# A change to a kernel

A Trainium2 kernel in raw Bass. Each change is traced through the code before it is run; then its result is given, and at the end why.

## The inputs

From the reference program:

~~~python
D_MODEL = 1024
BATCH = 1
SEQ = 256
DEPTH = 2
FOX_HEADS = 4
FOX_HEAD_DIM = 64
MOBA_HEADS = 4
MOBA_HEAD_DIM = 64
MOBA_BLOCK = 256
MOBA_TOPK = 3
MOBA_Q_CHUNK = 32
MLA_HEADS = 8
MLA_NOPE_DIM = 64
MLA_ROPE_DIM = 32
MLA_V_DIM = 64
MLA_Q_RANK = 256
MLA_KV_RANK = 128
ROPE_THETA = 10000.0
T5_BUCKETS = 32
T5_MAX_DISTANCE = 128
Q_BLOCK = 128
D_FF = -(-8 * D_MODEL // (3 * 256)) * 256
RMS_EPS = 1e-6
FOX_W = FOX_HEADS * FOX_HEAD_DIM
MOBA_W = MOBA_HEADS * MOBA_HEAD_DIM
MLA_W = MLA_HEADS * MLA_V_DIM
MIX_WIDTH = FOX_W + MOBA_W + MLA_W
IN_SIZES = (FOX_W, FOX_W, FOX_W, FOX_HEADS, MOBA_W, MOBA_W, MOBA_W, MLA_Q_RANK, MLA_KV_RANK, MLA_ROPE_DIM)
IN_WIDTH = 3 * FOX_W + FOX_HEADS + 3 * MOBA_W + MLA_Q_RANK + MLA_KV_RANK + MLA_ROPE_DIM
DEPTH_2 = 4
CHUNK = 64
N_MIXERS = 3
NORM_EPS = 1e-6
N_SUBLAYER_NORMS = 6
HG_EXPAND = 128
HG_HEADS = D_MODEL // HG_EXPAND
HG_F_DIM = HG_HEADS * HG_EXPAND
HG_V_DIM = D_MODEL // HG_HEADS
HG_BLOCK = 16
HG_MID = HG_BLOCK // 2
def setup_inputs(seed=0):
    out = dict(first_inputs(seed))
    for name, value in second_inputs(seed + 1).items():
        if name != "x":
            out[name + "_2"] = value
    return out
def setup_inputs(seed=0):
    import zlib
    import numpy as np
    out = dict(_drawn_inputs(seed))
    spreads = {}
    factors = {}
    for name, (base, spread) in spreads.items():
        noise = np.random.default_rng([zlib.crc32(name.encode()), seed]).standard_normal(out[name].shape)
        drawn = base * np.exp(spread * noise) if base else spread * noise
        out[name] = __import__('jax').numpy.asarray(drawn.astype(out[name].dtype))
    for name, factor in factors.items():
        out[name] = (out[name] * factor).astype(out[name].dtype)
    return out
~~~

## The kernel

This version passes the check below. Parts that the changes do not touch are left out, as marked.

~~~python
from contextlib import ExitStack, contextmanager
import numpy as np
import concourse.bass as bass
from concourse import mybir
F32 = mybir.dt.float32
F32R = mybir.dt.float32r
U32 = mybir.dt.uint32
ALU = mybir.AluOpType
ACT = mybir.ActivationFunctionType
AXX = mybir.AxisListType.X
P = 128
S = 256
NT = S // P
D = 1024
KD = D // P
# ... lines 16 to 30 left out
HB = 16
NHB = P // HB
ADA_W = 2 * D
T5_W = 384
POOL_WINDOWS = (2, 4, 8, 16)
# ... lines 36 to 42 stand in the diff
FFN_JOBS = ({"E1": SCALE_JOBS[0:1], "A1": GATE_JOBS[0:1], "E2": GATE_JOBS[1:2], "A2": [GATE_JOBS[2], SCALE_JOBS[1]], "E3": GATE_JOBS[3:4],
             "A3": [(0, 0), SCALE_JOBS[2]], "E4": [(0, 1), (0, 2)], "A4": [(0, 3)], "E5": [(0, 4)], "A5": [(0, 5), SCALE_JOBS[3]],
             "E6": [(0, 6), (0, 7)], "A6": [(1, 0)], "E7": [(1, 1)], "A7": [(1, 2)], "E8": [(1, 3)], "A8": [(1, 4)], "E9": [(1, 5)], "A9": [(1, 6)],
             "E10": [(1, 7)]},
            {"A1": GATE_JOBS[0:1], "A2": GATE_JOBS[1:2], "A3": GATE_JOBS[2:3], "A4": GATE_JOBS[3:4]})
# ... lines 48 to 51 left out
HEADS = [("fox", h) for h in range(4)] + [("mla", h) for h in range(8)] + [("moba", h) for h in range(4)]
SUM_ROWS = (64, 0, 96, 32)
GROUPS = {"fox": (0, 0, 256), "moba": (1, 256, 512), "mla": (2, 512, 1024)}
# ... lines 55 to 93 left out
class Steps:
# ... lines 95 to 99 left out
    def step(self, name, sem=None, by=1):
        sem = sem or self.own
        key = sem.name
        self.count[key] = self.count.get(key, 0) + by
        if name:
            self.table[name] = (sem, self.count[key], tuple(i for i, _, _ in self.loops))
        return by
    def alias(self, other, name):
        self.table[other] = self.table[name]
    def sem_of(self, name):
        return self.table[name][0] if name in self.table else self.own
    def at(self, name, back=0):
        if name not in self.table:
            return 1
        sem, value, where = self.table[name]
        mine = {i: reg for i, reg, _ in self.loops}
        for i in where:
            if i not in mine:
                value += (self.trips[i] - 1) * self.per.get((i, sem.name), 0)
        if back:
            value -= back * self.per.get((self.loops[-1][0], sem.name), 0)
        for i in where:
            if i in mine:
                value = mine[i] * self.per.get((i, sem.name), 0) + value
        return value
# ... lines 125 to 134 left out
        before, r, n = dict(self.count), self.r, self.n
# ... lines 136 to 145 left out
def program(nc, A, out, table, per, trips):
    ctx = ExitStack()
    with ctx:
# ... lines 149 to 152 left out
        tmp = sb("tmp", [P, D])
# ... lines 154 to 165 left out
        post = [sb(f"post{i}", [P, D]) for i in range(2)]
        rows = sb("rows", [P, P])
        col = sb("col", [P, 278])
        M = sb("M", [P, 19932])
        at = [0]
        def m(shape):
            n = int(np.prod(shape))
            v = M[:, at[0]:at[0] + n]
            at[0] += n
            assert at[0] <= M.shape[1], at[0]
# ... lines 176 to 180 left out
        C_MIXA, C_MIXB, C_FFNA, C_FFNB = 40, 48, 56, 64
        C_SUB = 72
        C_LB, C_GN, C_SUBLN, C_PSCALE, C_LBV, C_OML, C_SUBS, C_BIAS, C_PART = 168, 200, 202, 203, 212, 228, 244, 246, 262
        B = [ctx.enter_context(nc.psum_tensor(f"B{i}", [P, 512], F32)) for i in range(4)]
        Yt = ctx.enter_context(nc.psum_tensor("Y", [P, NT, D], F32))
        B += [Yt[:, i // 2, (i % 2) * 512:(i % 2) * 512 + 512] for i in range(4)]
        B = [b[:, :] for b in B]
# ... lines 188 to 190 left out
        vector_step, gpsimd_step = sem("vector_step"), sem("gpsimd_step")
# ... lines 192 to 211 left out
        acc = m([ADA_W])
# ... lines 213 to 237 left out
        at[0] = 0
# ... lines 239 to 246 left out
        ends, sums = m([4, NHB + 1]), m([4, NHB + 1])
# ... lines 248 to 255 left out
        at[0] = 0
# ... lines 257 to 270 left out
        at[0] = 0
# ... lines 272 to 288 left out
        def gains(p):
# ... lines 290 to 334 left out
        def _(sp):
# ... lines 336 to 355 left out
            def ffn(p, wgu, wdn):
                def jobs(place):
                    for n, (what, i) in enumerate(jobs_of(p).get(place, ()), job_number(p, place, 0) or 0):
# ... lines 359 to 361 left out
                        if n == 0 or p == "F1":
                            sp.wait_ge(vector_step, st.at(f"M{p[1]}.x1"))
# ... lines 364 to 456 left out
            sp.wait_ge(output_stored, st.at("out1"))
        @block.tensor
        def _(pe):
# ... lines 460 to 648 left out
            def ffn(p, after=lambda c: None):
# ... lines 650 to 681 left out
                for c in range(2):
                    for t in range(NT):
                        mm = pe.transpose(B[6][:, c * S + t * P:c * S + t * P + P],
                                          tmp[:, 2 * S + t * CH + c * P:2 * S + t * CH + c * P + P], ident[:, :])
# ... lines 686 to 707 left out
            def mixer1(l):
                p = f"M{l}"
# ... lines 710 to 713 left out
                def at(e):
                    st.r = first + MIX_LOADS[l].index(e)
# ... lines 716 to 749 left out
                def scores(j):
# ... lines 751 to 757 left out
                    if kind == "mla" and h % 2 == 0:
# ... lines 759 to 763 left out
                    for t in range(NT):
                        o, qs, w = tiles_of(B[j % 2], t), slice(t * P, t * P + P), (t + 1) * P
                        if kind == "fox":
                            mm = pe.matmul(o, qf[:, h, qs], kf[:, h, 0:w], start=True, stop=True)
                        elif kind == "moba":
# ... lines 769 to 779 left out
                def values(j):
# ... lines 781 to 786 left out
                    v, c = (vc, h) if kind == "mla" else (vfm, h + 4 * (kind == "moba"))
# ... lines 788 to 816 left out
                def dense(s):
# ... lines 818 to 836 left out
                        turn_latents(s // 2 - 1)
                    elif s == 10:
                        pe.wait_ge(vector_step, st.at(f"{p}.k_m.ev"))
                        turn_group("fox")
                    elif s == 11:
# ... lines 842 to 860 stand in the diff
                        scores(s)
                    if 2 <= s < 18:
                        turn(s - 2)
                    if s >= 3:
# ... lines 865 to 880 stand in the diff
            def sum_rows(name, src, banks):
                for c, b in enumerate(banks):
                    mm = pe.matmul(B[b], ones[:, :], src[:, c * 512:c * 512 + 512], start=True, stop=True)
                mm.then_inc(tensor_step, st.step(name))
            def sum_columns(name, src, o, by=ones[:, :], which=None):
                for k in range(src.shape[1] // P) if which is None else which:
                    mm = pe.matmul(o[:, k:k + P], src[:, k * P:k * P + P], by, start=True, stop=True)
                mm.then_inc(tensor_step, st.step(name))
            def hgrn(p):
                def stationary_unit(u, e, c):
                    if c:
                        pe.wait_ge(st.sem_of(f"{p}.{e}{c - 1}.ev"), st.at(f"{p}.{e}{c - 1}.ev"))
                    stationary(B[u], f"{p}.{e}{c}")
                def moving_unit(u, e, c, halfway=None):
                    if c:
                        pe.wait_ge(st.sem_of(f"{p}.{e}{c - 1}.ev"), st.at(f"{p}.{e}{c - 1}.ev"))
                    moving([[(B[u][:, t * CH:t * CH + CH], CH)] for t in range(NT)], f"{p}.{e}{c}", CH, h_hi, h_lo, KD, CH, halfway)
                def scores(c):
                    bi, bx, bs = (0, 2, 3) if c == 3 else (4, 6, 7)
                    pe.wait_ge(vector_step, st.at(f"{p}.qk{c}"))
                    if c == 3:
                        for e in "qfvg":
                            pe.wait_ge(st.sem_of(f"{p}.{e}3.ev"), st.at(f"{p}.{e}3.ev"))
# ... lines 904 to 906 left out
                    for h in range(2):
                        for t in range(NT):
                            ts = slice(t * P, t * P + P)
                            mm = pe.matmul(B[bi][:, (2 * h + t) * P:(2 * h + t) * P + P], k_r[c % 2][:, h, ts],
                                           q_r[c % 2][:, h, ts], start=True, stop=True)
# ... lines 912 to 986 left out
            def diff(p):
                units = {}
                def half(e, c):
                    b = B[{"q2": 1, "q3": 1, "q1": 1, "q0": 2, "k1": 2, "k2": 2, "k3": 2}.get(e, 0)]
                    if c == 0:
# ... lines 992 to 994 left out
                        if before:
                            pe.wait_ge(st.sem_of(f"{p}.{before}.ev"), st.at(f"{p}.{before}.ev"))
# ... lines 997 to 1121 left out
            def bias_rows():
# ... lines 1123 to 1127 left out
                mm.then_inc(tensor_step, st.step("t5.rows"))
            def columns(name, n, b, src):
                pe.wait_ge(st.sem_of(f"{name}.loaded"), st.at(f"{name}.loaded"))
# ... lines 1131 to 1154 left out
            def between_chunks(c):
# ... lines 1156 to 1161 left out
                elif c == 4:
                    pe.wait_ge(scalar_step, st.at("W.col"))
                    pe.wait_ge(job_summed, st.at("F0.acc2"))
                    sum_rows("F0.rows2", acc[:, D:2 * D], (2, 3))
                elif c == 8:
                    pe.wait_ge(vector_step, st.at("F0.post"))
# ... lines 1168 to 1171 left out
            def gate_of_last(c):
                if c == 6:
                    pe.wait_ge(job_summed, st.at("F1.acc2"))
# ... lines 1175 to 1180 left out
            pe.wait_ge(vector_step, st.at("F1.post"))
# ... lines 1182 to 1186 left out
        def _(act):
# ... lines 1188 to 1200 left out
            def boundary(post, p, prev=None, lead=0):
                if unscaled(p):
                    act.wait_ge(st.sem_of(f"{post}.y0"), st.at(f"{post}.y0"))
# ... lines 1204 to 1206 left out
                    act.wait_ge(st.sem_of(f"{post}.y1"), st.at(f"{post}.y1"))
# ... lines 1208 to 1215 left out
                if modulated(p):
                    act.wait_ge(st.sem_of(f"{post}.y0"), st.at(f"{post}.y0"))
# ... lines 1218 to 1220 left out
                    act.wait_ge(st.sem_of(f"{post}.y1"), st.at(f"{post}.y1"))
# ... lines 1222 to 1230 left out
                for t in range(NT):
                    if post:
                        act.wait_ge(st.sem_of(f"{post}.y{t}"), st.at(f"{post}.y{t}"))
# ... lines 1234 to 1254 left out
            def to_h(p, t, a=None, b=None):
                a, b = gains(p) if a is None else (a, b)
# ... lines 1257 to 1265 left out
            def ffn(p, lead, after=lambda c: None):
                def move_low(p, tag, which, banks):
                    for c in range(2):
                        mm = copy(low_part[:, c * S:c * S + S], B[banks[c]][:, S:2 * S])
                    mm.then_inc(scalar_step, st.step(f"{p}.{tag}.{which}_low"))
                def body(tag, prev, before=True):
# ... lines 1272 to 1275 left out
                    if folded(p) and before:
                        move_low(p, tag, "gate", GATE_BANKS)
                        act.wait_ge(vector_step, st.at(f"{p}.{tag}.scaled"))
                        act.activation(tmp[:, 0:2 * S], gate_scaled, ACT.Silu).then_inc(scalar_step, st.step(f"{p}.{tag}.silu"))
                    elif folded(p):
                        act.wait_ge(gpsimd_step, st.at(f"{p}.rs"))
                        for t in range(NT):
                            mm = act.activation(tmp[:, t * S:t * S + S], B[0][:, t * S:t * S + S], ACT.Silu, scale=stat[:, 2, t:t + 1])
                        mm.then_inc(scalar_step, st.step(f"{p}.{tag}.silu"))
                    else:
                        act.activation(tmp[:, 0:2 * S], B[0], ACT.Silu).then_inc(scalar_step, st.step(f"{p}.{tag}.silu"))
# ... lines 1287 to 1298 left out
                    act.activation(a_hi[:, 0:2, :].rearrange("p a b -> p (a b)"), tmp[:, 2 * S:4 * S] if before else B[6], ACT.Copy)\
# ... lines 1300 to 1316 left out
                act.activation(tmp[:, 0:2 * S], gate_scaled if folded(p) else B[0], ACT.Silu).then_inc(scalar_step, st.step(f"{p}.last.silu"))
                hi(2 * D)
                act.wait_ge(vector_step, st.at(f"{p}.last.mul"))
                act.activation(h_hi[:, 0:2, :], shape3(tmp[:, 2 * S:4 * S], 2), ACT.Copy)\
# ... lines 1321 to 1330 left out
            def mixer1(l):
                p = f"M{l}"
# ... lines 1333 to 1413 left out
                for s in range(19):
# ... lines 1415 to 1420 left out
                        act.wait_ge(unit_multiplied, st.at(f"{p}.v_m"))
                        copy(vfm[:, :, CH:2 * CH], shape3(B[4], 2)).then_inc(scalar_step, st.step(f"{p}.v_m.ev"))
                    if 2 <= s < 18:
                        move_turned(s - 2)
                    if s < 16:
# ... lines 1426 to 1432 stand in the diff
                    elif s == 7:
# ... lines 1434 to 1439 stand in the diff
                group_to_h("mla")
                group_squares("moba", 3)
                hi_of("out1")
                group_to_h("moba")
                st.r = first + len(MIX_LOADS[l])
                hi(LEAD)
            def hgrn(p):
# ... lines 1447 to 1472 left out
                def decays(c):
# ... lines 1474 to 1484 left out
                    act.activation(start_fall, sums[:, 1:4:2, 0:NHB], ACT.Exp).then_inc(scalar_step, st.step(f"{p}.e{c}"))
# ... lines 1486 to 1522 left out
            def diff(p):
# ... lines 1524 to 1542 left out
                def squares(u):
# ... lines 1544 to 1547 left out
                    act.activation(tmp[:, 0:2 * S], B[3], ACT.Square).then_inc(scalar_step, st.step(f"{p}.osq{u}"))
# ... lines 1549 to 1583 left out
            def pooling(p):
# ... lines 1585 to 1605 left out
                for g in POOL_ORDER:
                    act.wait_ge(st.sem_of(f"{p}o.tr{g}"), st.at(f"{p}o.tr{g}"))
# ... lines 1608 to 1628 left out
            act.wait_ge(tensor_step, st.at("t5.rows"))
# ... lines 1630 to 1671 left out
        def _(dve):
# ... lines 1673 to 1692 left out
            def ts(o, i, a, b, op0=ALU.mult, op1=ALU.add):
                return dve.tensor_scalar(o, i, a, b, op0, op1) if b is not None else \
                    dve.tensor_scalar(o, i, a, None, op0)
            def tt(o, a, b, op):
                return dve.tensor_tensor(o, a, b, op)
# ... lines 1698 to 1704 left out
            def boundary(done, p, n=0, factor=1.0, lead=0):
                def post_norm(t):
                    dve.wait_ge(scalar_step, st.at(f"{done}.psq{t}"))
                    dve.wait_ge(st.sem_of(f"{done}.post"), st.at(f"{done}.post"))
# ... lines 1709 to 1715 left out
                def post_norm_halves(t):
                    dve.wait_ge(scalar_step, st.at(f"{done}.psq{t}"))
                    dve.wait_ge(st.sem_of(f"{done}.post"), st.at(f"{done}.post"))
# ... lines 1719 to 1755 left out
            def to_h(p, t, a=None, b=None):
                a, b = gains(p) if a is None else (a, b)
                for g in range(KD // part_of(p)):
                    to_h_part(p, t, g, a, b)
            def to_h_part(p, t, g, a=None, b=None):
                    a, b = gains(p) if a is None else (a, b)
# ... lines 1762 to 1766 left out
                    elif b:
                        for k in range(n * g, n * g + n):
                            ts(tmp[:, k * P:k * P + P], part(k), a(k), b(k))
                        dve.drain()
                    for k in range(n * g, n * g + n):
# ... lines 1772 to 1774 left out
                        elif b:
                            i = dve.tensor_tensor(o, tmp[:, k * P:k * P + P], h, ALU.subtract)
# ... lines 1777 to 1779 left out
            def ffn(p, lead, after=lambda c: None):
                def jobs(place):
                    for n, (what, i) in enumerate(jobs_of(p).get(place, ()), job_number(p, place, 0) or 0):
# ... lines 1783 to 1786 left out
                        if what in ("gate", "scale"):
                            o, tag = (acc[:, D:2 * D], f"{p}.even{i}") if what == "gate" else (acc_scale, f"M1.scale_even{i}")
                            if i == 0 and what == "scale":
                                dve.wait_ge(bias_loaded, st.at("M1.bias_scale"))
                            elif i == 0:
                                dve.wait_ge(bias_loaded, st.at(f"M{p[1]}.bias2"))
# ... lines 1793 to 1795 left out
                            dve.scalar_tensor_tensor(o, v[:, D:2 * D], col[:, C_C + 2 * i + 1:C_C + 2 * i + 2], o, ALU.mult, ALU.add)\
                                .then_inc(job_summed, st.step(f"{p}.acc2" if what == "gate" else "M1.acc_scale", job_summed))
                        else:
                            o = acc if what else acc_next
                            if i == 0:
                                dve.wait_ge(bias_loaded, st.at("M1.bias1" if what else "M1.bias_scale"))
                            dve.scalar_tensor_tensor(o, v, col[:, C_C + i:C_C + i + 1], o, ALU.mult, ALU.add)\
                                .then_inc(job_summed, st.step(f"M1.acc{what}", job_summed))
                def join(tag, which, banks):
                    dve.wait_ge(scalar_step, st.at(f"{p}.{tag}.{which}_low"))
                    for c in range(2):
                        s = slice(c * S, c * S + S)
                        i = tt(gate_scaled[:, s], B[banks[c]][:, 0:S], low_part[:, s], ALU.add)
# ... lines 1809 to 1820 left out
                def body(tag, prev, before=True, c=0):
# ... lines 1822 to 1832 left out
                    tt(tmp[:, 2 * S:4 * S], tmp[:, 0:2 * S], gate_scaled if wide(p, tag) else B[1], ALU.mult)\
# ... lines 1834 to 1839 left out
                    tt(flat(a_lo[:, 0:2, :]), tmp[:, 2 * S:4 * S] if before else B[6], flat(a_hi[:, 0:2, :].bitcast(F32)), ALU.subtract)\
# ... lines 1841 to 1860 left out
                tt(tmp[:, 2 * S:4 * S], tmp[:, 0:2 * S], B[1], ALU.mult)\
                    .then_inc(vector_step, st.step(f"{p}.last.mul"))
                dve.wait_ge(scalar_step, st.at(f"{p}.last.ahi"))
                tt(h_lo[:, 0:2, :], shape3(tmp[:, 2 * S:4 * S], 2), h_hi[:, 0:2, :].bitcast(F32), ALU.subtract)\
# ... lines 1865 to 1874 left out
            def mac(p, third, k, o):
# ... lines 1876 to 1879 left out
                dve.scalar_tensor_tensor(o, raw[st.r % RING][:, 0:ADA_W], col[:, C_C + k:C_C + k + 1], o,
                                                 ALU.mult, ALU.add).then_inc(unit_split, st.step(f"{p}.acc{third}", unit_split))
                st.r += 1
            def first_mac(k):
# ... lines 1884 to 1886 left out
                i = dve.scalar_tensor_tensor(acc, v, c, acc, ALU.mult, ALU.add) if k else ts(acc, v, c, None)
                i.then_inc(unit_split, st.step("M0.ring", unit_split))
                st.r += 1
            def early_mac(i):
# ... lines 1891 to 1897 left out
                if i < len(EARLY_SUMMED) - 1:
                    dve.scalar_tensor_tensor(acc, v, c, acc, ALU.mult, ALU.add).then_inc(early_summed, 1)
                else:
                    for g in range(2):
                        o = half_columns(acc, g)
# ... lines 1903 to 1917 left out
            def first_modulation(l):
                dve.wait_ge(scalar_step, st.at(f"L{l}.col"))
                dve.wait_ge(tensor_step, st.at(f"M{l}.cols0"))
                ts(col[:, C_MIXB:C_MIXB + KD], B[3][:, 0:KD], 1.0, None)
                dve.scalar_tensor_tensor(col[:, C_MIXA:C_MIXA + KD], B[3][:, KD:2 * KD], 1.0, col[:, C_MIX:C_MIX + KD],
                                         ALU.add, ALU.mult).then_inc(vector_step, st.step(f"M{l}.ada0"))
            def ffn_scale(p, cols, o):
# ... lines 1925 to 1935 stand in the diff
                first = st.r - 2
                def at(e):
                    st.r = first + MIX_LOADS[l].index(e)
                def lo_of(e):
                    at(e)
                    lo(2 * D if e[:3] == "out" else MIX_COLUMNS.get(e, KD * CH))
                def mac_of(i):
                    if l == 0:
                        at(f"m{i}")
                        mac(p, 1, i, acc)
                def scale_of(i):
                    if l == 0:
# ... lines 1948 to 1950 left out
                        dve.scalar_tensor_tensor(tmp[:, :], v[:, 0:D], col[:, C_C + 2 * i:C_C + 2 * i + 1], tmp[:, :], ALU.mult, ALU.add)\
                            .then_inc(vector_step, st.step(f"M0.even{i}"))
                        dve.wait_ge(vector_step, st.at(f"M0.even{i}"))
                        dve.scalar_tensor_tensor(tmp[:, :], v[:, D:2 * D], col[:, C_C + 2 * i + 1:C_C + 2 * i + 2], tmp[:, :], ALU.mult, ALU.add)\
                            .then_inc(vector_step, st.step(f"M0.scale{i}"))
                        if i == 3:
                            st.alias("M0.acc2", "M0.scale3")
                heads = lambda dst, b, name: (
                    ts(dst[0:HD, 0:4:2, :], shape3(b[0:HD, :], 2), 1.0, None),
                    ts(dst[HD:P, 1:4:2, :], shape3(b[HD:P, :], 2), 1.0, None).then_inc(vector_step, st.step(name)))
                lo_of("v_f")
                mac_of(0)
                lo_of("q_f")
                scale_of(0)
                dve.wait_ge(gpsimd_step, st.at(f"{p}.rsl"))
                for t in range(NT):
                    ts(lat[:, t, 0:CH], lat[:, t, 0:CH], stat[:, 2, 2 * t:2 * t + 1], None)
                    ts(lat[:, t, CH:CH + P], lat[:, t, CH:CH + P], stat[:, 2, 2 * t + 1:2 * t + 2], None).then_inc(vector_step, st.step(f"{p}.latn{t}"))
                mac_of(1)
                lo_of("uq")
# ... lines 1971 to 1976 left out
                lo_of("ukv0")
                scale_of(1)
                lo_of("k_f")
# ... lines 1980 to 1982 left out
                ts(qlat[:, 1, :, :].rearrange("p h d -> p (h d)")[:, 0:512], B[3], 1.0, None).then_inc(vector_step, st.step(f"{p}.uq.ev1"))
                mac_of(2)
                lo_of("ukv1")
                def up_latents(c):
                    dve.wait_ge(unit_multiplied, st.at(f"{p}.ukv{c}"))
                    for t in range(NT):
                        v = B[[(0, 4), (5, 1)][c][t]].rearrange("p (h d) -> p h d", h=4)
                        ts(klat[:, t, 4 * c:4 * c + 4, 0:HD], v[:, :, 0:HD], 1.0, None)
                        ts(vc[:, t, c * CH:c * CH + CH].rearrange("p (h d) -> p h d", h=4), v[:, :, HD:P], 1.0, None).then_inc(vector_step, st.step(f"{p}.ukv{c}.ev"))
                up_latents(0)
                lo_of("q_m")
# ... lines 1994 to 1998 left out
                def maxima(j):
# ... lines 2000 to 2003 left out
                    for t in range(NT):
                        w, s = (t + 1) * P, 2 * j + t
                        bias = t5_bias[:, h, S - w:S] if kind == "moba" else causal[:, S - w:S]
                        st.apart()
                        i = dve.tensor_tensor_reduce(tiles_of(ssb[:, j % 3, :], t), tiles_of(B[j % 2], t), bias,
                                                     -(MLA_QK ** -0.5) if kind == "mla" else -1.0, BIG,
                                                     ALU.add, ALU.min, stats[:, 0, s:s + 1])
                    i.then_inc(vector_step, st.step(f"{p}.m{j}"))
                def move_keys(g):
                    dve.wait_ge(tensor_step, st.at(f"{p}.ctk{g}"))
                    ts(kcT[0:MLA_QK, 2 * g:2 * g + 2, :], shape3(B[7][0:MLA_QK, :], 2), 1.0, None).then_inc(vector_step, st.step(f"{p}.ck{g}"))
# ... lines 2015 to 2023 left out
                def normed(kind):
                    n, a, b = GROUPS[kind]
                    dve.wait_ge(gpsimd_step, st.at(f"{p}.ors.{kind}"))
                    for t in range(NT):
                        ts(osb[:, t, a:b], osb[:, t, a:b], stat[:, 2, 3 * t + n:3 * t + n + 1], None).then_inc(vector_step, st.step(f"{p}.on.{kind}"))
                def group_to_h(kind):
                    n, a, b = GROUPS[kind]
                    dve.wait_ge(scalar_step, st.at(f"{p}.ohh.{kind}"))
                    for k in range(a // P, b // P):
# ... lines 2033 to 2038 stand in the diff
                    if s == 0:
                        lo_of("k_m")
                    elif s == 1:
                        scale_of(2)
                    elif s == 2:
                        lo_of("v_m")
                        scale_of(3)
                    elif s == 3:
                        move_keys(0)
                        mac_of(3)
# ... lines 2049 to 2083 stand in the diff
                group_to_h("mla")
# ... lines 2085 to 2090 stand in the diff
                layer = int(p[0]) // 3
                nexts = iter([KD * CH] * 14 + [2 * D] * 2)
                def follow():
                    lo(next(nexts))
                def forget(c):
# ... lines 2096 to 2102 left out
                    for h in range(2):
                        k = 2 * c + h + 8 * layer
                        ts(hf[:, h, :], hf[:, h, :], col[:, C_OML + k:C_OML + k + 1], col[:, C_LBV + k:C_LBV + k + 1]).then_inc(vector_step, st.step(f"{p}.f{c}.{h}"))
                    dve.wait_ge(vector_step, st.at(f"{p}.f{c}.1"))
                    ts(flat(hk), flat(hf), -1.0, 1.0).then_inc(vector_step, st.step(f"{p}.k{c}"))
                    follow()
                def sums_of(c):
# ... lines 2110 to 2116 left out
                    ts(ends[:, :, 1:NHB + 1], flat(hb)[:, HB - 1:2 * S:HB].rearrange("p (a b) -> p a b", a=4), 1.0, None)\
# ... lines 2118 to 2120 left out
                    dve.tensor_tensor_scan(flat(sums), tile_mask, flat(ends), 0.0, ALU.mult, ALU.add)\
                        .then_inc(vector_step, st.step(f"{p}.sums{c}"))
                    dve.wait_ge(vector_step, st.at(f"{p}.sums{c}"))
                    grid = [P, 4, NHB, NHB]
                    after = sums[:, :, 1:NHB + 1]
# ... lines 2126 to 2129 left out
                    ts(flat(gaps), flat(gaps), 0.0, None, ALU.min).then_inc(vector_step, st.step(f"{p}.dl{c}"))
# ... lines 2131 to 2162 left out
                def state(c):
# ... lines 2164 to 2166 left out
                    ts(flat(S0), B[3 if c == 3 else 7][:, 2 * P:4 * P], 1.0, None).then_inc(vector_step, st.step(f"{p}.S0{c}"))
                def heads_of(c):
                    return ho[:, :, c * CH:c * CH + CH].rearrange("p t (h d) -> p t h d", h=2)
                def gated(c):
# ... lines 2171 to 2175 left out
                    ts(hstat[:, 4:8], hstat[:, 0:4], 1.0 / P, EPS).then_inc(vector_step, st.step(f"{p}.oms{c}"))
# ... lines 2177 to 2223 left out
            def diff(p):
                dve.wait_ge(vectors_loaded, st.at(f"{p}.const"))
                for h in range(DIFF_H):
                    ts(dbias[:, h, :], cdist, -(2.0 ** (-8.0 * (h + 1) / DIFF_H)), None)
# ... lines 2228 to 2249 left out
                ts(col[:, C_SUBS:C_SUBS + 1], col[:, C_SUBLN:C_SUBLN + 1], 1.0 - lam_init, None)
                dve.drain()
                ts(lam2[:, 5:6], lam2[:, 4:5], -lam_init, None, ALU.add)
# ... lines 2253 to 2263 left out
                def combine(j):
# ... lines 2265 to 2271 left out
                    ts(dt1[:, j % 2, 0:w], dp[:, (i + 1) % 4, 0:w], dstat[:, 2, i + 1:i + 2], lam2[:, 5:6],
# ... lines 2273 to 2276 left out
                def sums(u):
                    dve.wait_ge(scalar_step, st.at(f"{p}.osq{u}"))
                    dve.tensor_reduce(dstat[:, 3, 8 * u:8 * u + 4], tmp[:, 0:2 * S].rearrange("p (a b) -> p a b", a=4), AXX, ALU.add)\
                        .then_inc(vector_step, st.step(f"{p}.oss{u}"))
# ... lines 2281 to 2292 left out
                for s in range(19):
# ... lines 2294 to 2301 left out
                    if s in (7, 11, 15):
                        sums(s // 4 - 1)
# ... lines 2304 to 2311 left out
                sums(3)
# ... lines 2313 to 2355 left out
            def lower_bounds():
# ... lines 2357 to 2377 left out
                ts(col[:, C_OML:C_OML + 16], col[:, C_LBV:C_LBV + 16], -1.0, 1.0)
# ... lines 2379 to 2389 left out
            to_h_part("M0", 0, 1)
            lo(LEAD)
            to_h("M0", 1)
            def between_chunks(c):
                if c == 3:
# ... lines 2395 to 2407 stand in the diff
            boundary("F0", "M1", 1, 1.0, LEAD)
            mixer1(1)
            boundary("M1", "F1", 0, 1.0, LEAD)
            ffn("F1", LEAD, gate_of_last)
            boundary("F1", names[0], 1, 1.0, LEAD)
# ... lines 2413 to 2420 left out
        def _(pool):
# ... lines 2422 to 2431 left out
            def folded_rms(post, t):
                pool.wait_ge(scalar_step, st.at(f"{post}.psq{t}"))
                i = 4 + t
                pool.tensor_scalar(stat[:, 1, i:i + 1], stat[:, 0, i:i + 1], 1.0 / D, stat[:, 3, t:t + 1], ALU.mult, ALU.add)\
                    .then_inc(gpsimd_step, st.step(f"{post}.prs{t}.ms"))
                pool.wait_ge(gpsimd_step, st.at(f"{post}.prs{t}.ms"))
                pool.tensor_tensor(stat[:, 2, i:i + 1], stat[:, 1, i:i + 1], half_power[:, 0:1], ALU.pow)\
                    .then_inc(gpsimd_step, st.step(f"{post}.prs{t}"))
            def unshifted(p, t):
                c = C_MIXB if p[0] == "M" else C_FFNB
# ... lines 2442 to 2448 left out
            def boundary(post, p):
                for t in range(NT):
                    if folded(post):
                        folded_rms(post, t)
                    elif post:
                        rms(f"{post}.prs{t}", f"{post}.psq{t}", 4 + t, 5 + t, D)
# ... lines 2455 to 2468 left out
            def acc_bias(third, l, o):
                pool.memset(o, 0.0).then_inc(gpsimd_step, st.step(f"M{l}.zero{third}"))
                pool.wait_ge(gpsimd_step, st.at(f"M{l}.zero{third}"))
                pool.dma_start(o[0:1, :], A["b_ada"][l:l + 1, third * ADA_W:third * ADA_W + ADA_W])\
                    .then_inc(bias_loaded, st.step(f"M{l}.bias{third}", bias_loaded, 16))
# ... lines 2474 to 2480 left out
            def group_norm(p, kind):
                n, a, b = GROUPS[kind]
                both = slice(n, n + 4, 3)
                pool.wait_ge(scalar_step, st.at(f"{p}.osq.{kind}1"))
                st.apart()
                pool.tensor_scalar(stat[:, 1, both], stat[:, 0, both], 1.0 / (b - a), EPS, ALU.mult, ALU.add)\
                    .then_inc(gpsimd_step, st.step(f"{p}.oms.{kind}"))
                pool.wait_ge(gpsimd_step, st.at(f"{p}.oms.{kind}"))
                st.apart()
                pool.tensor_tensor(stat[:, 2, both], stat[:, 1, both], half_power[:, 0:2], ALU.pow)\
                    .then_inc(gpsimd_step, st.step(f"{p}.ors.{kind}"))
            def mixer1(l):
                p = f"M{l}"
# ... lines 2494 to 2519 left out
                for e in ("uq.ev", "uq.ev1"):
                    pool.wait_ge(st.sem_of(f"{p}.{e}"), st.at(f"{p}.{e}"))
# ... lines 2522 to 2538 left out
                    st.apart()
                    pool.tensor_tensor(o1, r[0], r[1], ALU.subtract)
                    pool.tensor_tensor(o2, r[2], r[3], ALU.add).then_inc(gpsimd_step, st.step(f"{p}.r{tag}"))
                    pool.wait_ge(gpsimd_step, st.at(f"{p}.r{tag}"))
                    st.apart()
# ... lines 2544 to 2554 stand in the diff
                pool.wait_ge(gpsimd_step, st.at(f"{p}.zero"))
                def rates(c):
                    pool.wait_ge(vector_step, st.at(f"{p}.oms{c}"))
                    pool.tensor_tensor(hstat[:, 8:12], hstat[:, 4:8], half_power[:, 0:4], ALU.pow)\
                        .then_inc(gpsimd_step, st.step(f"{p}.orr{c}"))
# ... lines 2560 to 2587 left out
            def constants_for(i):
                pool.wait_ge(vector_step, st.at("F1.x1" if i == 0 else f"{i - 1}m.x1"))
# ... lines 2590 to 2608 left out
            def layer_vectors(l, name):
                for v, r, k in (("g_mix_pre", 0, 8), ("g_ffn_pre", 8, 8), ("g_group", 16, 8), ("g_q_lat", 24, 2),
                                ("g_kv_lat", 26, 1)):
                    pool.dma_start(rows[r:r + k, :], vec(A[v], l))\
# ... lines 2613 to 2619 left out
            pool.dma_start(rows[27:43, :], A["b_ada"][0:1, 0:ADA_W].rearrange("a (k p) -> (a k) p", p=P))\
# ... lines 2621 to 2630 left out
            def gain_row(name, g, l):
                v = A["g_mix_post" if name[0] == "M" else "g_ffn_post"]
                pool.dma_start(post[g][:, :], v[l:l + 1, :].to_broadcast([P, D]))\
                    .then_inc(post_gain_loaded[g], st.step(f"{name}.gain", post_gain_loaded[g], 16))
# ... lines 2635 to 2646 left out
            acc_bias(1, 0, acc)
            pool.wait_ge(vector_step, st.at("M0.h1.1"))
            pool.memset(tmp[:, :], 0.0).then_inc(gpsimd_step, st.step("M0.zero_scale"))
            pool.wait_ge(gpsimd_step, st.at("M0.zero_scale"))
            pool.dma_start(tmp[0:1, :], A["b_ada"][0:1, 2 * ADA_W:2 * ADA_W + D]).then_inc(scale_bias_loaded, 16)
# ... lines 2652 to 2656 left out
            gain_row("F0", 1, 0)
            mixer1(0)
            boundary("M0", "F0")
            pool.wait_ge(vector_step, st.at("M0.x1"))
            gain_row("M1", 0, 1)
            acc_bias(0, 1, acc_next)
# ... lines 2663 to 2665 left out
            pool.wait_ge(vector_step, st.at("F0.h1.3"))
# ... lines 2667 to 2676 left out
            pool.wait_ge(tensor_step, st.at("F0.rows2"))
            acc_bias(1, 1, acc)
            boundary("F0", "M1")
            pool.wait_ge(vector_step, st.at("F0.x1"))
            gain_row("F1", 1, 1)
            mixer1(1)
            boundary("M1", "F1")
            def post_gain(s):
# ... lines 2685 to 2687 left out
                pool.dma_start(post[s % 2][:, :], A["norm_gains_2"][i, 2 * j + 1:2 * j + 2, :].to_broadcast([P, D]))\
                    .then_inc(post_gain_loaded[s % 2], st.step(f"{names[s]}.post", post_gain_loaded[s % 2], 16))
            pool.wait_ge(vector_step, st.at("M1.x1"))
            post_gain(0)
            boundary("F1", names[0])
            pool.wait_ge(vector_step, st.at("F1.x1"))
# ... lines 2694 to 2721 left out
~~~

## The check

Each version is built for the chip and then run in the instruction-level simulator with its race detector on. The run must end, and the outputs must be finite and agree with the reference within bounds. A version can fail by a data race, a semaphore race, a deadlock, NaN or inf, wrong values, a read of memory that it has not written, or a refusal by the build. The simulator fills memory that was never written with NaN and refuses most reads of bytes that still belong to an earlier tile.

## Change 1, to the kernel above

~~~diff
--- before.py
+++ after.py
@@ -36,7 +36,7 @@
 DIFF_LAYER, DIFF_H = 1, 8
 STEP_UNITS = (3, 3)
 MIX_LOADS = (("c_q", "c_kv", "v_f", "m0", "q_f", "m1", "uq", "ukv0", "k_f", "m2", "ukv1", "q_m", "k_m", "v_m", "m3",
-              "out0", "m4", "m5", "m6", "m7", "out2", "out3", "out1"),
+              "m4", "m5", "m6", "out0", "out2", "m7", "out3", "out1"),
              ("c_q", "c_kv", "v_f", "q_f", "uq", "ukv0", "k_f", "ukv1", "q_m", "k_m", "v_m", "out0", "out2", "out3", "out1"))
 GATE_JOBS = [("gate", i) for i in range(4)]
 SCALE_JOBS = [("scale", i) for i in range(4)]
@@ -842,19 +842,21 @@
                         pe.wait_ge(scalar_step, st.at(f"{p}.v_m.ev"))
                         pe.wait_ge(scalar_step, st.at(f"{p}.cq3"))
                         pe.wait_ge(vector_step, st.at(f"{p}.ck3"))
-                        pe.wait_ge(st.sem_of(f"{p}.acc1"), st.at(f"{p}.acc1"))
-                        sum_rows(f"{p}.rows1", acc[:, 0:D], (6, 7))
-                        sum_columns(f"{p}.cols1", acc[:, D:2 * D], B[4])
-                        if l == 0:
-                            pe.wait_ge(vector_step, st.at("M0.acc2"))
-                            sum_columns("M0.cols2", tmp, B[4][:, 8:16 + P])
-                    elif s == 13:
+                        if l:
+                            sums((6, 7), 4)
+                    elif s == (13 if l else 12):
                         units["out0"] = take("out0")
                         pe.wait_ge(vector_step, st.at(f"{p}.oh.fox"))
-                        pe.wait_ge(vector_step, st.at(f"{p}.ada1"))
-                        if l == 0:
-                            pe.wait_ge(vector_step, st.at("M0.ada2"))
+                        if l:
+                            pe.wait_ge(vector_step, st.at(f"{p}.ada1"))
                         out_unit(units["out0"], 0, 0)
+                def sums(row_banks, column_bank):
+                    pe.wait_ge(st.sem_of(f"{p}.acc1"), st.at(f"{p}.acc1"))
+                    sum_rows(f"{p}.rows1", acc[:, 0:D], row_banks)
+                    sum_columns(f"{p}.cols1", acc[:, D:2 * D], B[column_bank])
+                    if l == 0:
+                        pe.wait_ge(vector_step, st.at("M0.acc2"))
+                        sum_columns("M0.cols2", tmp, B[column_bank][:, 8:16 + P])
                 for s in range(19):
                     dense(s)
                     if s < 16:
@@ -865,16 +867,22 @@
                         values(s - 3)
                 pe.wait_ge(vector_step, st.at(f"{p}.m15"))
                 turn_group("mla")
-                pe.wait_ge(vector_step, st.at(f"{p}.post"))
+                if l:
+                    pe.wait_ge(vector_step, st.at(f"{p}.post"))
                 out_unit(units["out0"], 0, 1).then_inc(unit_multiplied, st.step(f"{p}.out0", unit_multiplied))
                 units["out2"] = take("out2")
                 pe.wait_ge(vector_step, st.at(f"{p}.oh.mla"))
                 out_unit(units["out2"], 2, 0)
                 turn_group("moba")
                 out_unit(units["out2"], 2, 1).then_inc(unit_multiplied, st.step(f"{p}.out2", unit_multiplied))
+                if l == 0:
+                    pe.wait_ge(vector_step, st.at(f"{p}.ob3"))
+                    sums((0, 1), 3)
                 def ready(t, i):
                     if i and t == 0:
                         pe.wait_ge(vector_step, st.at(f"{p}.oh.moba"))
+                    if i and t and l == 0:
+                        pe.wait_ge(vector_step, st.at(f"{p}.post"))
                 at("out3")
                 into_y_pair(p, (f"{p}.out3", f"{p}.out1"), [(h_hi[:, 2 * u:2 * u + 2, :], h_lo[:, 2 * u:2 * u + 2, :]) for u in (3, 1)],
                             False, True, ready, MIX_LOADS[l].index("out1") - MIX_LOADS[l].index("out3") - 1)
@@ -1426,7 +1434,7 @@
                         exponentials(s)
                     if s == 1:
                         hi_of("v_m")
-                    elif s == 4:
+                    elif s == 4 and l or s == 6 and not l:
                         hi_of("out0")
                     elif s == 9:
                         hi_of("out2")
@@ -1434,6 +1442,7 @@
                         group_squares("fox", 0)
                     elif s == 10:
                         group_to_h("fox")
+                    elif s == 12:
                         hi_of("out3")
                     elif s == 15:
                         group_squares("mla", 2)
@@ -1925,11 +1934,11 @@
                 dve.wait_ge(tensor_step, st.at(f"{p}.{cols}"))
                 dve.scalar_tensor_tensor(col[:, C_FFNA:C_FFNA + KD], o[:, 0:KD], 1.0,
                                          col[:, C_FFN:C_FFN + KD], ALU.add, ALU.mult).then_inc(vector_step, st.step(f"{p}.ada2"))
-            def gate_gain(p, g, rows, gains):
+            def gate_gain(p, g, rows, gains, banks):
                 dve.wait_ge(tensor_step, st.at(rows))
                 dve.wait_ge(st.sem_of(gains), st.at(gains))
                 for c in range(2):
-                    tt(g[:, c * 512:c * 512 + 512], g[:, c * 512:c * 512 + 512], B[(6, 7)[c] if p[0] == "M" else (2, 3)[c]], ALU.mult)\
+                    tt(g[:, c * 512:c * 512 + 512], g[:, c * 512:c * 512 + 512], B[banks[c]], ALU.mult)\
                         .then_inc(vector_step, st.step(f"{p}.post"))
             def mixer1(l):
                 p = f"M{l}"
@@ -2033,6 +2042,13 @@
                         i = dve.scalar_tensor_tensor(h_lo[:, k, :], B[group_banks(kind)[(k - a // P) // 2]][:, (k % 2) * S:(k % 2) * S + S],
                                                      col[:, C_GROUP + k:C_GROUP + k + 1], h_hi[:, k, :].bitcast(F32), ALU.mult, ALU.subtract)
                     i.then_inc(vector_step, st.step(f"{p}.oh.{kind}"))
+                def modulation(row_banks, column_bank):
+                    b = B[column_bank]
+                    dve.wait_ge(tensor_step, st.at(f"{p}.cols1"))
+                    ts(col[:, C_FFNB:C_FFNB + KD], b[:, 0:KD], 1.0, None).then_inc(vector_step, st.step(f"{p}.ada1"))
+                    if l == 0:
+                        ffn_scale(p, "cols2", b[:, 8:16])
+                    gate_gain(p, post[0], f"{p}.rows1", f"{p}.gain", row_banks)
                 for s in range(19):
                     if s < 16:
                         maxima(s)
@@ -2049,35 +2065,38 @@
                     elif s == 4:
                         dve.wait_ge(unit_multiplied, st.at(f"{p}.k_m"))
                         heads(km, B[5], f"{p}.k_m.ev")
-                        lo_of("out0")
+                        if l:
+                            lo_of("out0")
                     elif s == 5:
                         move_keys(1)
                         mac_of(4)
                     elif s == 6:
                         mac_of(5)
+                    elif s == 7:
                         outputs(0)
-                    elif s == 7:
                         move_keys(2)
-                        mac_of(6)
                     elif s == 8:
                         normed("fox")
-                        mac_of(7)
+                        mac_of(6)
                     elif s == 9:
                         move_keys(3)
-                        lo_of("out2")
+                        lo_of("out2" if l else "out0")
                     elif s == 10:
                         outputs(1)
-                        lo_of("out3")
                     elif s == 11:
                         group_to_h("fox")
+                        if l == 0:
+                            lo_of("out2")
                     elif s == 12:
-                        dve.wait_ge(tensor_step, st.at(f"{p}.cols1"))
-                        ts(col[:, C_FFNB:C_FFNB + KD], B[4][:, 0:KD], 1.0, None).then_inc(vector_step, st.step(f"{p}.ada1"))
-                        if l == 0:
-                            ffn_scale(p, "cols2", B[4][:, 8:16])
-                        gate_gain(p, post[0], f"{p}.rows1", f"{p}.gain")
+                        if l:
+                            modulation((6, 7), 4)
+                            lo_of("out3")
+                        else:
+                            mac_of(7)
                     elif s == 14:
                         outputs(2)
+                        if l == 0:
+                            lo_of("out3")
                     elif s == 16:
                         normed("mla")
                 outputs(3)
@@ -2085,6 +2104,8 @@
                 normed("moba")
                 lo_of("out1")
                 group_to_h("moba")
+                if l == 0:
+                    modulation((0, 1), 3)
                 st.r = first + len(MIX_LOADS[l])
                 lo(LEAD)
             def hgrn(p):
@@ -2395,13 +2416,13 @@
                     lower_bounds_in()
                 elif c == 5:
                     lower_bounds()
-                    gate_gain("F0", post[1], "F0.rows2", "F0.gain")
+                    gate_gain("F0", post[1], "F0.rows2", "F0.gain", (2, 3))
                 elif c == 9:
                     first_modulation(1)
                     ffn_scale("M1", "cols_scale", B[2])
             def gate_of_last(c):
                 if c == 7:
-                    gate_gain("F1", post[1], "F1.rows2", "F1.gain")
+                    gate_gain("F1", post[1], "F1.rows2", "F1.gain", (2, 3))
             mixer1(0)
             boundary("M0", "F0", 0, 1.0, LEAD)
             ffn("F0", LEAD, between_chunks)
@@ -2544,11 +2565,11 @@
                 for t in range(NT):
                     i = pool.tensor_copy(klat[:, t, :, HD:], krot[:, t, :].unsqueeze(1).to_broadcast([P, MLA_H, ROPE]))
                 i.then_inc(gpsimd_step, st.step(f"{p}.rope"))
-                group_norm(p, "fox")
-                pool.wait_ge(tensor_step, st.at(f"{p}.cols1"))
-                acc_bias(2, l, acc)
-                group_norm(p, "mla")
-                group_norm(p, "moba")
+                for kind in ("fox", "mla", "moba"):
+                    group_norm(p, kind)
+                    if kind == ("fox" if l else "moba"):
+                        pool.wait_ge(tensor_step, st.at(f"{p}.cols1"))
+                        acc_bias(2, l, acc)
             def hgrn(p):
                 pool.memset(key_32, 0.0)
                 pool.memset(key_64, 0.0).then_inc(gpsimd_step, st.step(f"{p}.zero"))
~~~

### Trace

1. Hunks in order.
- `MIX_LOADS[0]`: out0 moves behind m6; m7 moves behind out2. Load ring only.
- PE dense: at s==11, layer 1 keeps its sums in banks (6,7) and 4. Layer 0 skips them and takes out0 at s==12. `sums` is new.
- PE tail: the `post` wait becomes layer 1 only. Layer 0 waits `ob3`, then calls `sums((0, 1), 3)`. `ready` gains a `post` wait.
- ACT: hi of out0 at s==6 for layer 0; hi of out3 at s==12.
- DVE: `gate_gain` takes banks; `modulation` is new; macs and lo calls are rescheduled; layer 0 runs `modulation((0, 1), 3)` after moba's `group_to_h`.
- F0/F1 gate gains pass (2,3).
- Pool: `acc_bias(2)` follows moba's norm for layer 0.

2. Ring order. The new list is c_q 0, c_kv 1, v_f 2, m0 3, q_f 4, m1 5, uq 6, ukv0 7, k_f 8, m2 9, ukv1 10, q_m 11, k_m 12, v_m 13, m3 14, m4 15, m5 16, m6 17, out0 18, out2 19, m7 20, out3 21, out1 22. That is 23 entries, as before. DVE takes m3 at s=3, m4 at 5, m5 at 6, m6 at 8, out0 at 9, out2 at 11, m7 at 12, out3 at 14 and out1 in the tail, so it is monotone. ACT takes out0 at 6, out2 at 9, out3 at 12, out1 last. `st.r` is set by `index(e)`, so indices follow the list. ACT at s=6 asks for unit 18 while DVE still owes m6 (17), which needs nothing from ACT's hi(out0) directly. The loader and RING are left out; no cycle shows in the printed lines.

3. Layer 1: does it change? DVE has out0 lo at s=4, out2 at 9, and out3 now at s=12 after modulation. ACT's out3 hi moves from 10 to 12. PE takes out3 after the loop. `outputs(0)` moves from s=6 to s=7. PE's values(s-3) reuse of that output bank waits in left-out lines. Head 4's values are at s=7 in PE and DVE's `outputs(0)` is at its s=7, after maxima(7), whose scores(7) precede values(4) on PE. No loop closes on the printed order.

4. PE s==12 for layer 0: `out_unit(units["out0"], 0, 0)` needs h of fox, from DVE s=11, and lo of out0, from DVE s=9. DVE s=11 needs maxima(11), whose scores(11) come before PE's s=12. Progress holds. Its Y banks are covered by the kept `oh.fox`, `v_m.ev`, `cq3` and `ck3` waits; sums no longer occupy 4, 6 or 7 in layer 0, so dropping `post`, `ada1` and `ada2` loses nothing for those banks.

5. Does tmp survive until the late `sum_columns("M0.cols2", tmp, ...)`? scale_of(3) ends at s=2. `group_squares("fox", 0)` already ran while tmp was live in the old order, so its scratch should not be tmp, though its body is left out. The M0 boundary's activations wait for `M0.y0`, which PE increments after the sums. MATMULs complete in program order, as the Trainium skill's tensor-engine page states, so tmp has been read by then.

6. Does acc survive? `acc_bias(2, l, acc)` still waits `cols1`, emitted after rows1. mac 7 at s=12 is the last writer, and PE waits `acc1`. Pool reaches the memset after moba's norm. The DVE norm of moba needs only `ors.moba`, which precedes that wait, so Pool cannot block it.

7. Does the end deadlock? PE: turn moba, out2 second half, wait ob3, sums, then out3/out1 with `oh.moba` and `post`. DVE: normed, lo out1, `group_to_h("moba")`, wait cols1, cols2, rows1, post. Each wait is met by an earlier instruction of the other engine. The post wait at t=1, i=1 follows sums. No cycle. For out1's lo, the split-slot rule is left out.

8. Banks 0, 1 and 3 at the sums. PE has waited `oh.mla`, so mla's turned banks have been read; `ob3` frees the last output bank. moba's bank comes from `group_banks`, left out; the choice of 0, 1 and 3 is consistent with moba in bank 2.

9. The order inside bank 3. PE issues cols1 (eight matmuls writing `o[:, k:k+P]`, columns 0..134), which increments at its last matmul. It then waits `M0.acc2`, met since s=2, and starts cols2 into `B[3][:, 8:16 + P]`, columns 8..142. DVE does:
`dve.wait_ge(tensor_step, st.at(f"{p}.cols1"))`
`ts(col[:, C_FFNB:...], b[:, 0:KD], 1.0, None)`
This reads bank 3, columns 0..7, all partitions. Bytes are disjoint from cols2, but the bank and quadrants are the same. What orders the read against cols2? The wait names cols1 only, and PE does not wait for ada1 before cols2.

10. Was it ordered before? Old sums ran in PE's dense(11); cols2 was issued before scores(12). DVE at s=12 first ran `maxima(12)`, which depends on scores(12). PE completes in order, so cols2 had finished before DVE read B[4]. That hidden order vanishes: after moba's `group_to_h`, DVE has no event later than the out2/turn work except cols1. DVE can be sitting at the wait when cols1 fires, since rows1 (two 512-wide) and cols1 (eight 128-wide) come first on PE while DVE's two k-tiles need only ACT's `ohh.moba`. Then the `ts` read and up to eight cols2 matmuls overlap in bank 3. The Trainium skill's PSUM page makes TensorE write and VectorE read of one bank × quadrant a collision even at disjoint columns.

11. Other readers. ffn_scale waits cols2, after which PE writes only Y banks (4 to 7). gate_gain reads banks 0 and 1 after rows1; PE does not return there before post. The columns C_FFNA/C_FFNB are written before post, which y1 follows; y0 does not imply them, and the boundary's reads after y0 are left out. Names: both nested functions are defined before their first calls, and every operand is SBUF or a single PSUM input, legal for DVE.

12. Weighing: ring order, buffers and progress close. The open place is bank 3 in layer 0: a DVE read of columns 0..7 beside PE's cols2 writes, formerly ordered through maxima(12) and now by nothing. Whether it is reported depends on the detector working per bank. The forecast is a PSUM bank conflict, with finite right values the alternative.

Verdict before the run: it fails with a data race (chance of passing: 36 in 100).

### Result

The version failed with a data race.

~~~text
PsumBankConflict: PSUM bank conflict (core 0): DVE READ(B3) and the earlier PE WRITE(B3) both use PSUM bank 3, partitions 0-31, and nothing orders them: the earlier instruction is PE instruction #742 and engine DVE is only synchronized with PE instructions through #734.
Prior Instruction I-1870 :  PE Matmult out=[dt.float32@B3_set+15:[[512, 128], [1, 128]]] in=[dt.float32@ones_set:[[128, 128], [1, 128]], dt.float32@tmp_set+896:[[1024, 128], [1, 128]]] start_tensor_calc=True stop_tensor_calc=True tile_size=(128, 128) tile_position=(0, 0)  update:S[tensor_step]++1
Current Instruction I-16284 : DVE TensorScalarPtr wait:S[tensor_step]>=73 out=[dt.float32@col_set+64:[[278, 128], [1, 8]]] in=[dt.float32@B3_set:[[512, 128], [1, 8]], 1] op0=AluOpType.mult reverse0=False op1=AluOpType.bypass reverse1=False apply_transpose=False is_tensor_scalar_addr=False is_scalar_tensor_tensor=False is_tensor_tensor_scan=False negate_second_output=False  update:S[vector_step]++1
~~~

## Trying a fix

Steps 9 and 10 found this fault. Matmult I-1870, instruction #742, writes `B3_set+15` from `tmp_set+896`: it is the eighth of `M0.cols2`. DVE's `C_FFNB` read, held only for `M0.cols1`, is synchronized through #734, eight matmuls earlier.

~~~diff
--- before.py
+++ after.py
@@ -2045,5 +2045,5 @@
                 def modulation(row_banks, column_bank):
                     b = B[column_bank]
-                    dve.wait_ge(tensor_step, st.at(f"{p}.cols1"))
+                    dve.wait_ge(tensor_step, st.at(f"{p}.cols1" if l else f"{p}.cols2"))
                     ts(col[:, C_FFNB:C_FFNB + KD], b[:, 0:KD], 1.0, None).then_inc(vector_step, st.step(f"{p}.ada1"))
                     if l == 0:
~~~

The wait on `M0.cols2` puts all eight later matmuls before the read of bank 3, and `cols2` leaves columns 0 to 7 alone. PE reaches `cols2` without needing `ada1`, so no cycle forms; layer 1 keeps its wait. The remaining risk is a later reader of `col` or `post`, on ACT or Pool, whose left-out waits relied on the old early modulation. That is less likely than a pass. Chance of passing: 77 in 100.

The patched version passed the check.

The run confirms that layer 0's wait for `M0.cols2` orders the bank 3 read and that no later reader of `col` or `post` fails the check; the patched version was not run on a chip. The patch cures the fault and keeps the change. It takes away only the overlap of the `C_FFNB` copy with the cols2 matmuls, which the bank rule forbids. Having PE wait for `ada1` before cols2 would be another way to order the pair.

## Why change 1 failed

The rule is by bank and partition quadrant: disjoint columns do not make a TensorE write and a VectorE read safe together, as the Trainium skill's PSUM page states. Before the change the same wait came after `maxima(12)`, and PE issued `scores(12)` after cols2, so that order likely protected the read; the wait inside `maxima` is left out. The fault could also occur on a chip: the page measured such pairs raising `PSUM_COLLISION`.

The trace in hindsight. The forecast was right. Step 9 found the pair and step 10 the missing order. Step 12 left open whether the detector works per bank; the message settles that it does. Step 8's placing of moba in bank 2 is a guess, since `group_banks` is left out. Step 5 on the scratch of `group_squares`, step 3 on the output bank's waits and step 7 on out1's low part rest on left-out lines, as does step 10's link from `maxima(12)` to `scores(12)`. The patched version passed the check with these places unchanged.

To carry over. When reads of a PSUM bank move away from other work, check every matmul group that writes the same bank and partition quadrant, even where it writes other columns: either the reader waits for the group, or the group is held until the read is done. An earlier order may have come only from an unrelated wait in between.
